# A change to a kernel

A Trainium2 kernel in raw Bass. Each change is traced through the code before it is run; then its result is given, and at the end why.

## The inputs

From the reference program:

~~~python
D_MODEL = 1024
BATCH = 1
SEQ = 512
DEPTH = 1
DEC_BATCH = 8
DEC_SEQ = 1
PAST_LEN = 4096
PAGE_SIZE = 128
N_HEADS_A = 4
DK_A = 128
DV_A = 256
MLSTM_CHUNK = 128
D_B = 1024
N_GROUPS_B = 4
DG_B = D_B // N_GROUPS_B
CHUNK_B = 128
D_FF = 2816
CONV_W = 3
EPS = 1e-6
P_IN = 2 * N_HEADS_A * DK_A + 2 * N_HEADS_A * DV_A + 2 * N_HEADS_A + 2 * D_B + 2 * D_MODEL
kernel_name = "hybrid_mlstm_gmlp_convffn_step"
_drawn_inputs = setup_inputs
def setup_inputs(seed: int = 0) -> dict:
    key = jax.random.key(seed)
    ks = jax.random.split(key, 24)
    nrm = jax.random.normal
    f32 = jnp.float32
    inp = {}
    inp['x_prompt'] = nrm(ks[0], (BATCH, SEQ, D_MODEL), f32)
    inp['x_sample'] = nrm(ks[1], (DEC_BATCH, DEC_SEQ, D_MODEL), f32)
    inp['state_mlstm_C'] = 0.5 * nrm(ks[2], (DEPTH, DEC_BATCH, N_HEADS_A, DV_A, DK_A), f32)
    inp['state_mlstm_n'] = 0.5 * nrm(ks[3], (DEPTH, DEC_BATCH, N_HEADS_A, DK_A), f32)
    inp['state_mlstm_m'] = nrm(ks[4], (DEPTH, DEC_BATCH, N_HEADS_A), f32)
    inp['state_ffn_conv'] = nrm(ks[5], (DEPTH, DEC_BATCH, CONV_W - 1, 2 * D_FF), f32)
    inp['w_in'] = nrm(ks[6], (DEPTH, D_MODEL, P_IN), f32) * D_MODEL ** -0.5
    inp['b_igate'] = -1.0 + 0.1 * nrm(ks[7], (DEPTH, N_HEADS_A), f32)
    inp['b_fgate'] = 3.0 + 0.1 * nrm(ks[8], (DEPTH, N_HEADS_A), f32)
    inp['g_norm1'] = 1.0 + 0.05 * nrm(ks[9], (DEPTH, D_MODEL), f32)
    inp['g_vnorm'] = 1.0 + 0.05 * nrm(ks[10], (DEPTH, D_B), f32)
    inp['w_spatial'] = 0.5 * nrm(ks[11], (DEPTH, N_GROUPS_B, CHUNK_B, CHUNK_B), f32) * CHUNK_B ** -0.5
    inp['b_spatial'] = 1.0 + 0.1 * nrm(ks[12], (DEPTH, N_GROUPS_B, CHUNK_B), f32)
    inp['w_branch_a'] = nrm(ks[13], (DEPTH, N_HEADS_A * DV_A, D_MODEL), f32) * (N_HEADS_A * DV_A) ** -0.5
    inp['w_branch_b'] = nrm(ks[14], (DEPTH, D_B, D_MODEL), f32) * D_B ** -0.5
    inp['w_out'] = nrm(ks[15], (DEPTH, D_MODEL, D_MODEL), f32) * D_MODEL ** -0.5
    inp['g_norm2'] = 1.0 + 0.05 * nrm(ks[16], (DEPTH, D_MODEL), f32)
    inp['w_up'] = nrm(ks[17], (DEPTH, D_MODEL, 2 * D_FF), f32) * D_MODEL ** -0.5
    inp['conv_w'] = nrm(ks[18], (DEPTH, CONV_W, 2 * D_FF), f32) * CONV_W ** -0.5
    inp['conv_b'] = 0.02 * nrm(ks[19], (DEPTH, 2 * D_FF), f32)
    inp['w_down'] = nrm(ks[20], (DEPTH, D_FF, D_MODEL), f32) * D_FF ** -0.5
    inp['g_final'] = 1.0 + 0.05 * nrm(ks[21], (D_MODEL,), f32)
    return inp
def setup_inputs(seed=0):
    import zlib
    import numpy as np
    out = dict(_drawn_inputs(seed))
    spreads = {}
    factors = {'conv_b': 4.364}
    for name, (base, spread) in spreads.items():
        noise = np.random.default_rng([zlib.crc32(name.encode()), seed]).standard_normal(out[name].shape)
        drawn = base * np.exp(spread * noise) if base else spread * noise
        out[name] = __import__('jax').numpy.asarray(drawn.astype(out[name].dtype))
    for name, factor in factors.items():
        out[name] = (out[name] * factor).astype(out[name].dtype)
    return out
~~~

## The kernel

This version passes the check below. Parts that the changes do not touch are left out, as marked.

~~~python
from contextlib import ExitStack
import concourse.bass as bass
from concourse import mybir
F32 = mybir.dt.float32
F32R = mybir.dt.float32r
ALU = mybir.AluOpType
ACT = mybir.ActivationFunctionType
AX_X = mybir.AxisListType.X
P = 128
D_MODEL, SEQ, NB = 1024, 512, 8
NH, DK, DV = 4, 128, 256
NG, D_FF, CONV_W = 4, 2816, 3
EPS = 1e-6
TOK = SEQ + NB
HALF = TOK // 2
KT = D_MODEL // P
NC = SEQ // P
FT = D_FF // P
DVA = DV + 1
BIG = -3.0e38
S_FIRST = 0
S_GATE = 2
S_VB = 1
S_Q = S_VB + 8
S_U = S_Q + NH
S_K = S_U + 8
S_V = S_K + NH
S_O = S_V + 8
S_BY = S_O + 8
S_AY = S_BY + 16
S_WO = S_AY + 16
S_UP = S_WO + 8
S_DN = S_UP + 2 * FT
DN_CUTS = (0, 8, 15, 22)
N_SLOTS = S_DN + 3 * KT
Y_DVE = 5
XN_AT = ((), (), (), (), (0, 1), (2, 3), (4, 5), (6, 7))
WARM = 10
GW = 64
W_CUTS = (0, 2, 4, 8)
B_VB, B_SP, B_K, B_V, B_UNIT = 0, 8, 16, 20, 28
ROWB = 2 * NH * DK
ROW = ROWB + 4 * NH
class At:
    def __init__(self, c, i=None, s=0):
        self.c, self.i, self.s = c, i, s
    def __call__(self, extra=0):
        return self.c + extra if self.i is None else self.i * self.s + (self.c + extra)
    def half(self, extra=0):
        return self.c // 2 + extra if self.i is None else self.i * (self.s // 2) + (self.c // 2 + extra)
    def plus(self, k):
        return At(self.c + k, self.i, self.s)
def hybrid_layer(nc, ins, outs):
    with ExitStack() as ctx:
        base = nc.sbuf_base + 64 - nc.sbuf_base % 64
        ARENA = 190528
        fence = ctx.enter_context(nc.sbuf_tensor("arena", [P, (ARENA + 64) // 4], F32))
        assert fence is not None
        def at(name, shape, offset, dt=F32):
            return nc.alloc_sbuf_tensor_at(name, shape, dt, offset=base + offset)
        def sb(name, shape, dt=F32):
            return ctx.enter_context(nc.sbuf_tensor(name, shape, dt))
        def sem(name):
            return ctx.enter_context(nc.semaphore(name))
        XB = KT * TOK * 4
# ... lines 66 to 103 left out
        LAST = (DN_CUTS[3] - DN_CUTS[2]) * P
# ... lines 105 to 108 left out
        x0 = at("x0", [P, KT, TOK], M0)
# ... lines 110 to 113 left out
        qT = at("qT", [P, NH, TOK], Q0)
# ... lines 115 to 117 left out
        G0 = Q0 + 16512
        ig = at("ig", [NH, TOK], G0)
        fg = at("fg", [NH, TOK], G0 + 2080)
        lf = at("lf", [NH, TOK], G0 + 4160)
        bcum = at("bcum", [NH, SEQ], G0 + 6240)
        mmax = at("mmax", [NH, SEQ], G0 + 8288)
        g3 = at("g3", [P, SEQ], G0 + 10336)
        lfe = at("lfe", [NH, TOK], G0 + 12384)
        nmm = at("nmm", [NH, SEQ], G0 + 14464)
        ghi = at("ghi", [32 + NH, TOK], G0 + 14464)
        glo = at("glo", [32 + NH, TOK], G0 + 12384)
        assert Q0 + 41152 <= 165952
        xres = at("xres", [P, KT, TOK], Q0)
        acth = at("acth", [P, FT, TOK], Q0, F32R)
        R0 = 165952
        raw = [at(f"raw{t}", [P, KT * P], R0 + 4096 * t) for t in range(2)]
        whi = [at(f"whi{t}", [P, KT * P], R0 + 8192 + 4096 * t, F32R) for t in range(2)]
        wlo = [at(f"wlo{t}", [P, KT * P], R0 + 16384 + 4096 * t, F32R) for t in range(2)]
        assert R0 + 24576 == ARENA
        ident = sb("ident", [P, P])
        ones = sb("ones", [P, P])
        maskmin = sb("maskmin", [P, P])
        sp_at = nc.sbuf_base + 64 - nc.sbuf_base % 64
        sp_place = sb("sp_place", [P, 4160 // 4])
        assert sp_place is not None
        row2 = nc.alloc_sbuf_tensor_at("row2", [P, ROWB], F32, offset=sp_at)
        ws = nc.alloc_sbuf_tensor_at("ws", [P, NG, P], F32, offset=sp_at)
        bs = nc.alloc_sbuf_tensor_at("bs", [P, NG, P], F32, offset=sp_at + 2048)
        state = sb("state", [P, NH, DVA])
        ftmp_at = nc.sbuf_base + 64 - nc.sbuf_base % 64
        ftmp_place = sb("ftmp_place", [P, 2 * TOK + 16])
        assert ftmp_place is not None
# ... lines 150 to 156 left out
        def st(name, shape, offset):
            return nc.alloc_sbuf_tensor_at(name, shape, F32, offset=stage_at + offset)
# ... lines 159 to 167 left out
        def spare(name, offset):
            return nc.alloc_sbuf_tensor_at(name, [P, P], F32, offset=sp_at + offset)
# ... lines 170 to 176 left out
        gb = sb("gb", [NH, 2])
# ... lines 178 to 194 left out
        cq = sb("cq", [P, KT])
        srt = sb("srt", [NB, 12, NH])
        nd = sb("nd", [P, 2, 3])
        out_ps = [ctx.enter_context(nc.psum_tensor(f"out{t}", [P, 2, 512], F32)) for t in range(2)]
        trp = [ctx.enter_context(nc.psum_tensor(f"trp{t}", [P, NC, P], F32)) for t in range(2)]
        aux = ctx.enter_context(nc.psum_tensor("aux", [P, 2, 512], F32))
        def gate_cols(t, part=0):
            return t[:, :].rearrange("p (k m) -> p k m", k=KT)[:, :, part * GW:(part + 1) * GW]
        def vb_slot(j):
            return At(S_FIRST + j if j < 2 else S_VB + j)
        def piece(q):
            return slice(W_CUTS[q] * P, W_CUTS[q + 1] * P)
        scratch = nc.dram_tensor("scratch", (NB, ROW), F32).ap()
        maxima = nc.dram_tensor("maxima", (NH, SEQ), F32).ap()
        s_x = [sem(f"x_loaded{k}") for k in range(KT)]
        s_fw = [[sem(f"first_w{t}_loaded{q}") for q in range(2)] for t in range(2)]
        s_fh = sem("first_w_hi")
        s_fl = sem("first_w_lo")
        s_g = sem("gains_loaded")
        s_const = sem("consts_loaded")
        s_cp = sem("spatial_consts_loaded")
        s_ws = sem("spatial_weights_loaded")
        s_ss = sem("sample_states_loaded")
        s_init = sem("consts_made")
        s_tri = sem("triangles_made")
        s_sq = sem("squares_ready")
        s_sum = sem("square_sum_ready")
        s_ss1 = sem("square_sum_broadcast")
        s_gr = sem("gate_rows_scaled")
        s_v0 = sem("first_vb_scaled")
        s_vbg = sem("vb_gelu_ready")
# ... lines 226 to 233 left out
        w_loaded = [sem(f"w_loaded{t}") for t in range(2)]
# ... lines 235 to 237 left out
        evac = [sem(f"bank_emptied{t}") for t in range(2)]
# ... lines 239 to 248 left out
        s_ln = sem("softplus_ready")
        s_grow = sem("gate_rows")
# ... lines 251 to 319 left out
        def evacuated(eng, n):
            eng.wait_ge(evac[n.c % 2], n.half(2))
        block = ctx.enter_context(nc.Block())
        @block.sync
        def _(sp):
            def load(n, src, width=KT * P):
                p = n.c % 2
                if n.c >= 2:
                    sp.wait_ge(w_lo, n(-1))
                sp.dma_start(raw[p][:, 0:width], src).then_inc(w_loaded[p], 16)
            def load_slots(first, last):
                with sp.Fori(0, (last - first) // 2) as i:
                    for t in range(2):
                        n = At(first + t, i, 2)
                        load(n, wp[n()])
                if (last - first) % 2:
                    load(At(last - 1), wp[last - 1])
            wp = ins["w_slots"]
            def first_load(t, q):
                sp.dma_start(raw[t][:, piece(q)], wp[1 + t][:, piece(q)])\
                    .then_inc(s_fw[t][q] if q < 2 else w_loaded[t], 16)
            sp.dma_start(gains[:, :, :], ins["gains"]).then_inc(s_g, 16)
            for q, after in ((0, (1, 2)), (1, (3, 4)), (2, (5, 6, 7))):
                first_load(0, q)
                first_load(1, q)
                for k in after:
                    sp.dma_start(x0[:, k, :], ins["x_all"][:, k, :]).then_inc(s_x[k], 16)
            load(At(S_GATE), wp[0])
            load_slots(3, S_K)
            sp.wait_ge(s_xn, KT)
            for b in range(4):
                sp.dma_start(c_ring[:, b, :, :], ins["C_state"][b]).then_inc(s_cl[b], 16)
                load(At(S_K + b), wp[S_K + b])
            load_slots(S_V, S_O)
            sp.wait_ge(s_scr, 16)
            sp.dma_start(sc[:, :, :], scratch[:, ROWB:ROW].unsqueeze(0).broadcast_to([P, NB, 4 * NH])).then_inc(s_scal, 16)
            def load_row(b):
                sp.dma_start(rows[b % 4][:, :], scratch[b:b + 1, 0:ROWB].broadcast_to([P, ROWB])).then_inc(s_bc[b % 4], 16)
            for b in range(3):
                load_row(b)
                load(At(S_O + b), wp[S_O + b])
            sp.wait_ge(tr_done, B_UNIT)
            load_row(3)
            load(At(S_O + 3), wp[S_O + 3])
            for b in range(NB):
                t = b % 4
                sp.wait_ge(s_cn, b + 2)
                sp.dma_start(outs["C_sample"][b], c_ring[:, t, :, :]).then_inc(s_cs[t], 16)
                load(At(S_O + 4 + b), wp[S_O + 4 + b])
                if b + 4 < NB:
                    load_row(b + 4)
                    sp.wait_ge(s_cs[t], 16)
                    sp.dma_start(c_ring[:, t, :, :], ins["C_state"][b + 4]).then_inc(s_cl[t], 16)
            load_slots(S_O + 4 + NB, S_DN)
            with sp.Fori(0, KT // 2) as i:
# ... lines 375 to 377 left out
            def store_y(a, j0, j1):
                h = slice(a * HALF, (a + 1) * HALF)
                sp.dma_start(outs["y"][:, j0:j1, h], y[:, j0:j1, h]).then_inc(s_yout, 16)
            sp.wait_ge(s_y, Y_DVE)
            store_y(0, 0, Y_DVE)
            sp.wait_ge(s_yp, KT - Y_DVE)
            store_y(0, Y_DVE, KT)
            for count, j0, j1 in ((2, 0, 2), (4, 2, 4), (Y_DVE, 4, Y_DVE)):
                sp.wait_ge(s_y, Y_DVE + count)
                store_y(1, j0, j1)
            sp.wait_ge(s_yout, 16 * 7)
        @block.scalar
        def _(act):
            def A(out, in_, func=ACT.Copy, **kw_):
                return act.activation(out, in_, func, **kw_)
            def split(n, width=KT * P):
                p = n.c % 2
                act.wait_ge(w_loaded[p], n.half(1) * 16)
                if n.c >= 2:
                    act.wait_ge(done, n())
                A(whi[p][:, 0:width], raw[p][:, 0:width]).then_inc(w_hi, 1)
            def ready(n):
                act.wait_ge(done, n(2))
            def apart():
                act.wait_ge(done, 1)
            def both(t):
                return t.rearrange("p (a b) -> p a b", a=2)
            def out2(n):
                return out_ps[n.c % 2][:, :, 0:HALF]
            def smp(n):
                return out_ps[n.c % 2][:, 1, HALF - NB:HALF]
            def table_of_sqrt():
                A(unused[:, :], eps[:, :], ACT.Sqrt)
            act.dma_start(x0[:, 0, :], ins["x_all"][:, 0, :]).then_inc(s_x[0], 16)
            act.dma_start(gb[:, :], ins["gate_b"]).then_inc(s_const, 16)
            act.wait_ge(s_init, 1)
            table_of_sqrt()
            def first_hi(t, q):
                if q < 2:
                    act.wait_ge(s_fw[t][q], 16)
                else:
                    act.wait_ge(w_loaded[t], 16)
                A(whi[t][:, piece(q)], raw[t][:, piece(q)]).then_inc(s_fh if q < 2 else w_hi, 1)
            act.wait_ge(s_g, 16)
            for k in range(KT):
                act.wait_ge(s_x[k], 16)
                A(xuh[:, k, :], x0[:, k, :], scale=gains[:, 0, k:k + 1]).then_inc(s_xuh, 1)
                if k in (0, 2, 4):
                    first_hi(0, k // 2)
                    first_hi(1, k // 2)
            for k in range(KT):
                if k == 4:
                    act.wait_ge(w_loaded[0], 32)
                    act.wait_ge(done, At(S_GATE)())
                    A(gate_cols(whi[0]), gate_cols(raw[0])).then_inc(w_hi, 1)
                    A(both(ftmp[0][:, :]), out2(At(S_FIRST))).then_inc(evac[0], 1)
                A(xsq[:, k, :], x0[:, k, :], ACT.Square).then_inc(s_sq, 1)
            split(At(S_VB + 2))
            ready(At(S_FIRST + 1))
            A(both(ftmp[1][:, :]), out2(At(S_FIRST + 1))).then_inc(evac[1], 1)
            act.wait_ge(s_ss1, 1)
            act.wait_ge(s_init, 1)
            A(both(rbc1[:, :]), aux[:, :, 0:HALF], ACT.Sqrt, bias=eps[:, :], scale=1.0 / D_MODEL).then_inc(s_std, 1)
            ready(At(S_GATE))
            A(both(glo[:, :]), out_ps[0][GW:GW + 32 + NH, :, 0:HALF])
            A(both(ghi[:, :]), out_ps[0][0:32 + NH, :, 0:HALF]).then_inc(evac[0], 1)
            def normed_hi(k):
                act.wait_ge(s_xr, k + 1)
                A(xh[:, k, :], x0[:, k, :], scale=gains[:, 0, k:k + 1]).then_inc(s_xh, 1)
            def vb_gelu(j):
                if j < 2:
                    act.wait_ge(s_v0, j + 1)
                else:
                    evacuated(act, vb_slot(j))
                A(gvs[:, j, :], ftmp[j % 2][:, SEQ:TOK], ACT.Gelu_apprx_tanh)
                act.drain()
                A(ftmp[j % 2][:, :], ftmp[j % 2][:, :], ACT.Gelu_apprx_tanh).then_inc(s_vbg, 1)
            for j in range(2, 8):
                split(At(S_VB + j + 1))
                if j == 2:
                    vb_gelu(0)
                vb_gelu(j - 1)
                for k in XN_AT[j]:
                    normed_hi(k)
                if j == 4:
                    act.wait_ge(s_gr, 1)
                    act.wait_ge(s_const, 16)
                    A(lfe[:, :], fg[:, :], ACT.Abs, bias=gb[:, 1:2])
                    act.drain()
                    A(lfe[:, :], lfe[:, :], ACT.Exp, scale=-1.0)
                if j == 5:
                    act.drain()
                    A(lfe[:, :], lfe[:, :], ACT.Ln, bias=ones[0:NH, 0:1]).then_inc(s_ln, 1)
            split(At(S_VB + 9))
            vb_gelu(7)
            def q_step(j):
                n = At(S_Q + j)
                if j == 2:
                    act.wait_ge(s_vsr, 1)
                    A(rv[:, :], rv[:, :], ACT.Sqrt, bias=eps[:, :], scale=1.0 / D_MODEL).then_inc(s_rv, 1)
                split(n.plus(2))
                ready(n)
                A(both(qT[:, j, :]), out2(n)).then_inc(evac[n.c % 2], 1)
            for j in range(NH):
                q_step(j)
            def u_step(i, t, first=False):
                n = At(S_U + t, i, 2)
                j = i * 2 + t
                split(n.plus(2))
                apart()
                ready(n)
                if first:
                    act.wait_ge(tr_done, B_VB + 7 + t)
                else:
                    act.wait_ge(s_hbl, i * 2 + (t - 1))
                A(us[:, j, :], smp(n), ACT.Gelu_apprx_tanh)
                A(both(ftmp[t][:, :]), out2(n), ACT.Gelu_apprx_tanh).then_inc(evac[n.c % 2], 1)
                apart()
                act.wait_ge(s_hbp, i * 2 + (t + 1))
                A(hbh[:, j, 0:SEQ], ftmp[t][:, 0:SEQ]).then_inc(s_hbh, 1)
# ... lines 498 to 511 left out
            def k_side(h):
                act.wait_ge(s_darg, h + 1)
                A(d_exp[:, :], d_arg[:, :], ACT.Exp).then_inc(s_de, 1)
                for c in range(NC):
                    a = A(wq[:, c * P:(c + 1) * P], nmb[:, h, c * P:(c + 1) * P], ACT.Exp, bias=mpb[:, c, h:h + 1])
                a.then_inc(s_wq, 1)
                A(k_tok[:, :, h, :], trp[h % 2][:, :, :]).then_inc(tre[h % 2], 1)
            for h in range(NH):
# ... lines 520 to 528 left out
                A(ks[:, h, :], smp(n), scale=DK ** -0.5)
                A(both(ftmp[h % 2][:, :]), out2(n), scale=DK ** -0.5).then_inc(evac[n.c % 2], 1)
            def v_side(i, t):
                b = At(B_V + t, i, 2)
                apart()
                act.wait_ge(tr_done, b(1))
                A(v_tok[:, :, i, t * P:(t + 1) * P], trp[t][:, :, :]).then_inc(tre[t], 1)
            def v_step(i, t, first=False):
                n = At(S_V + t, i, 2)
                if first and t == 0:
                    k_side(NH - 1)
                else:
                    v_side(i - 1 + t, 1 - t)
                split(n.plus(2))
                apart()
                ready(n)
                act.wait_ge(tr_done, At(B_V + t, i, 2)(-1))
                A(vs[:, :, i * 2 + t], smp(n))
                A(both(ftmp[t][:, :]), out2(n)).then_inc(evac[n.c % 2], 1)
            for t in range(2):
                v_step(0, t, True)
# ... lines 550 to 552 left out
            act.wait_ge(s_sg, 1)
            A(srt[:, 4:7, :], srt[:, 4:7, :], ACT.Exp).then_inc(s_sge, 1)
            with act.Fori(1, 4) as i:
                for t in range(2):
                    v_step(i, t)
            v_side(3, 1)
            def o_step(i, t):
# ... lines 560 to 569 left out
                ready(n)
                A(both(so[:, b, :]), out2(n), ACT.Sigmoid).then_inc(evac[n.c % 2], 1)
            with act.Fori(0, 2) as i:
                for t in range(4):
# ... lines 574 to 576 left out
            with act.Fori(0, NC) as c:
                for t in range(4):
# ... lines 579 to 583 left out
                    if t % 2 == 0:
                        ready(n)
                        if t == 0:
                            act.wait_ge(s_hal, 1)
                        A(both(ftmp[t // 2][:, :]), out2(n), ACT.Sigmoid).then_inc(evac[n.c % 2], 1)
                    apart()
                    act.wait_ge(s_p, c * 4 + (t + 2))
                    A(hah[:, 2 * t:2 * t + 2, bass.ds(c * P, P)], so[:, 2 * t:2 * t + 2, bass.ds(c * P, P)])\
                        .then_inc(s_hah, 1)
            with act.Fori(0, KT) as i:
                n = At(S_AY, i, 2)
                split(n.plus(2))
                A(both(ftmp[0][:, :]), out2(n), ACT.Sigmoid).then_inc(evac[n.c % 2], 1)
                split(n.plus(3))
                apart()
                act.wait_ge(s_ms, i + 1)
                A(mh[:, i, :], merged[:, i, :]).then_inc(s_mh, 1)
            with act.Fori(0, KT // 2) as i:
                for t in range(2):
# ... lines 603 to 605 left out
                    act.wait_ge(s_x1, i * 2 + (t + 1))
                    A(x2h[:, i * 2 + t, :], x1[:, i * 2 + t, :], scale=gains[:, 2, bass.ds(i * 2 + t, 1)]).then_inc(s_x2h, 1)
            def up_step(i, first=False, last=False):
                for t in range(2):
# ... lines 610 to 631 left out
            def split_last():
                n = At(N_SLOTS - 1)
                act.wait_ge(w_loaded[n.c % 2], n.half(1) * 16)
                act.wait_ge(s_nc, 2 * FT)
                A(whi_last[:, :], raw[n.c % 2][:, 0:LAST]).then_inc(s_wh, 1)
            def dn_tile(i, t, last=False):
                for s in range(3):
                    n = At(S_DN + 3 * t + s, i, 6)
                    w = (3 * t + s + 2) % 3
                    split(n.plus(2), (DN_CUTS[w + 1] - DN_CUTS[w]) * P)
                if last:
                    split_last()
                dn_result(i, t)
            def dn_result(i, t):
                j = i * 2 + t
                apart()
                act.wait_ge(s_x2f, j + 1)
                act.wait_ge(s_accf, j + 1)
                A(sqa[:, :], x1[:, j, :], ACT.Square).then_inc(s_sqf, 1)
                A(xg[:, j, :], x1[:, j, :], scale=gains[:, 3, bass.ds(j, 1)])
# ... lines 652 to 658 left out
            for a in range(2):
                h = slice(a * HALF, (a + 1) * HALF)
                act.wait_ge(s_x2f, KT + a)
                A(sqa[:, h], x1[:, KT - 1, h], ACT.Square).then_inc(s_sqf, 1)
                A(xg[:, KT - 1, h], x1[:, KT - 1, h], scale=gains[:, 3, KT - 1:KT]).then_inc(s_xg, 1)
                act.wait_ge(s_ssf, a + 1)
                A(rbcf[:, h], aux[:, a, 0:HALF], ACT.Sqrt, bias=eps[:, :], scale=1.0 / D_MODEL).then_inc(s_stdf, 1)
                act.wait_ge(s_rf, a + 1)
                A(aux[:, a, 0:HALF], rbcf[:, h]).then_inc(s_rp, 1)
# ... lines 668 to 671 left out
        def _(dve):
            TT, TS, STT = dve.tensor_tensor, dve.tensor_scalar, dve.scalar_tensor_tensor
            def low(n, width=KT * P):
                p = n.c % 2
                dve.wait_ge(w_hi, n(1))
                TT(wlo[p][:, 0:width], raw[p][:, 0:width], whi[p][:, 0:width].bitcast(F32), ALU.subtract)\
                    .then_inc(w_lo, 1)
            def ready(n):
                dve.wait_ge(done, n(2))
            def both(t):
                return t.rearrange("p (a b) -> p a b", a=2)
            def out2(n):
                return out_ps[n.c % 2][:, :, 0:HALF]
            dve.memset(eps[:, :], EPS).then_inc(done, 1)
            dve.memset(mrun[:, :], 0.0).then_inc(s_init, 1)
            dve.memset(ones[:, :], 1.0).then_inc(evac[0], 1)
            dve.memset(nd[:, :, :], 0.0).then_inc(evac[1], 1)
            dve.memset(srt[:, :, :], 0.0).then_inc(tre[0], 1)
            dve.memset(dm[:, :, :, :], 0.0).then_inc(tre[1], 1)
            dve.memset(state[:, :, :], 0.0).then_inc(s_st, 1)
            def first_low(t, q):
                if q < 2:
                    dve.wait_ge(s_fh, 2 * q + t + 1)
                else:
                    dve.wait_ge(w_hi, t + 1)
                TT(wlo[t][:, piece(q)], raw[t][:, piece(q)], whi[t][:, piece(q)].bitcast(F32), ALU.subtract)\
                    .then_inc(s_fl if q < 2 else w_lo, 1)
            dve.wait_ge(s_g, 16)
            for k in range(KT):
# ... lines 701 to 721 left out
            def normed_low(k):
                dve.wait_ge(s_xh, k + 1)
                STT(xl[:, k, :], x0[:, k, :], gains[:, 0, k:k + 1], xh[:, k, :].bitcast(F32),
                    ALU.mult, ALU.subtract).then_inc(s_xn, 1)
            def scaled_vb(j):
                n = vb_slot(j)
                ready(n)
                if j >= 2:
                    dve.wait_ge(tr_done, B_VB + j - 1)
                TT(both(ftmp[j % 2][:, :]), out2(n), both(rbc1[:, :]), ALU.mult).then_inc(evac[n.c % 2], 1)
            def first_scaled(t):
                evacuated(dve, At(S_FIRST + t))
                TT(ftmp[t][:, :], ftmp[t][:, :], rbc1[:, :], ALU.mult).then_inc(s_v0, 1)
            def gate_rows():
                evacuated(dve, At(S_GATE))
                TT(ghi[:, :], ghi[:, :], glo[:, :], ALU.add)
                dve.drain()
                for at0, rows_ in ((0, ig), (32, fg)):
                    o = TT(rows_[:, :], ghi[at0:at0 + NH, :], rbc1[at0:at0 + NH, :], ALU.mult)
                o.then_inc(s_gr, 1)
            def gate_cumsums():
                dve.wait_ge(s_const, 16)
                TS(ig[:, :], ig[:, :], gb[:, 0:1], None, ALU.add)
                dve.wait_ge(s_ln, 1)
                TS(lf[:, :], fg[:, :], gb[:, 1:2], 0.0, ALU.add, ALU.min)
                dve.drain()
                TT(lf[:, :], lf[:, :], lfe[:, :], ALU.subtract)
                dve.drain()
                for c in range(NC):
                    s = slice(c * P, (c + 1) * P)
                    dve.tensor_tensor_scan(bcum[:, s], ones[0:NH, :], lf[:, s], 0.0, ALU.mult, ALU.add)
            def gate_maxima():
                dve.wait_ge(s_mp, 1)
                dve.drain()
                TT(g3[0:NH, :], ig[:, 0:SEQ], bcum[:, :], ALU.subtract)
                for c in range(NC):
                    s, e = slice(c * P, (c + 1) * P), (c + 1) * P
                    dve.drain()
                    dve.tensor_tensor_scan(mmax[:, s], g3[0:NH, s], g3[0:NH, s], mrun[:, c:c + 1], ALU.max, ALU.max)
                    dve.drain()
                    TT(mrun[:, c + 1:c + 2], bcum[:, e - 1:e], mmax[:, e - 1:e], ALU.add)
                    TS(g3[32:32 + NH, s], g3[0:NH, s], mmax[:, e - 1:e], None, ALU.subtract)
            def gate_outputs():
                dve.wait_ge(s_tri, 1)
                dve.drain()
                STT(g3[64:64 + NH, :], bcum[:, :], -1.0, mmax[:, :], ALU.mult, ALU.subtract)
                TS(nmm[:, :], mmax[:, :], -1.0, None, ALU.mult).then_inc(s_nmm, 1)
                last = mmax[:, :].rearrange("h (c t) -> h c t", c=NC)[:, :, P - 1]
                dve.drain()
                TT(bcum[:, 0:NC], mrun[:, 0:NC], last, ALU.subtract)
                dve.drain()
                i4 = ident[0:NH, 0:NH].unsqueeze(1).broadcast_to([NH, NC, NH])
                TT(dm[:, 0, :, :], bcum[:, 0:NC].unsqueeze(2).broadcast_to([NH, NC, NH]), i4, ALU.mult)
                TT(dm[:, 1, :, :], mrun[:, 0:NC].unsqueeze(2).broadcast_to([NH, NC, NH]), i4, ALU.mult)\
                    .then_inc(s_grow, 1)
            def vb_side(j):
                dve.wait_ge(tr_done, B_VB + j + 1)
                dve.tensor_copy(g_tok[:, :, j * P:(j + 1) * P], trp[j % 2][:, :, :]).then_inc(tre[j % 2], 1)
            def vb_step(j):
                scaled_vb(j - 1)
                if j == 3:
                    vb_side(0)
                low(At(S_VB + j + 1))
                if j == 3:
                    vb_side(1)
                    gate_rows()
                if j == 4:
                    vb_side(2)
                for k in XN_AT[j]:
                    normed_low(k)
                if j >= 4:
                    vb_side(j - 1)
            first_scaled(0)
            low(At(S_VB + 3))
            first_scaled(1)
            for j in range(3, 8):
                vb_step(j)
            scaled_vb(7)
            low(At(S_VB + 9))
            vb_side(7)
            dve.wait_ge(s_vbg, KT)
            TT(ssq[:, :, :], gvs[:, :, :], gvs[:, :, :], ALU.mult)
            dve.drain()
            dve.tensor_reduce(cq[:, :], ssq[:, :, :].rearrange("p f b -> p b f"), AX_X, ALU.add).then_inc(s_ssm, 1)
            low(At(S_Q + 2))
            gate_cumsums()
            low(At(S_Q + 3))
            gate_maxima()
            dve.wait_ge(s_vss, 1)
            dve.tensor_reduce(rv[:, 0:NC], acct[:, :, :], AX_X, ALU.add)
            dve.wait_ge(s_ssk, 1)
            dve.tensor_copy(rv[:, NC:NC + NB], aux[:, 1, 80:88]).then_inc(s_vsr, 1)
            dve.wait_ge(s_rv, 1)
            dve.reciprocal(rv[:, :], rv[:, :])
            low(At(S_Q + 4))
            gate_outputs()
            low(At(S_Q + 5))
            dve.wait_ge(s_cp, 48)
            dve.drain()
            def v_stage(i, t):
                cols = bass.ds(i * 2 * P + t * P, P) if not isinstance(i, int) else slice((i * 2 + t) * P, (i * 2 + t + 1) * P)
                for c in range(NC):
                    o = STT(vst[t][:, c, :], g_tok[:, c, cols], rv[:, c:c + 1], gvrow[:, cols], ALU.mult, ALU.mult)
                o.then_inc(s_vst, 1)
            def u_step(i, t, last=False):
                n = At(S_U + t, i, 2)
                j = i * 2 + t
                low(n.plus(2))
                b = At(B_SP + t, i, 2)
                dve.wait_ge(tr_done, b(1))
                TT(trp[t][:, :, :], trp[t][:, :, :],
                   bs[:, i, :].unsqueeze(1).broadcast_to([P, NC, P]), ALU.add)
                dve.drain()
                evacuated(dve, n)
                TT(ftmp[t][:, 0:SEQ], ftmp[t][:, 0:SEQ], trp[t][:, :, :].rearrange("p c t -> p (c t)"), ALU.mult)\
                    .then_inc(s_hbp, 1)
                if not last:
                    v_stage(i + t, 1 - t)
                dve.wait_ge(s_hbh, j + 1)
                TT(hbl[:, j, 0:SEQ], ftmp[t][:, 0:SEQ], hbh[:, j, 0:SEQ].bitcast(F32), ALU.subtract).then_inc(s_hbl, 1)
                dve.nop().then_inc(tre[t], 1)
# ... lines 843 to 863 left out
            def k_side(h):
# ... lines 865 to 874 left out
                dve.wait_ge(s_wq, h + 1)
                TT(qT[:, h, 0:SEQ], qT[:, h, 0:SEQ], wq[:, :], ALU.mult).then_inc(s_auxu, 1)
            for h in range(NH):
                if h >= 1:
# ... lines 879 to 881 left out
            R = lambda r: srt[:, r, :]
# ... lines 883 to 935 left out
            def o_step(i, t):
                cm, b = c_ring[:, t, :, :], i * 4 + t
                dve.wait_ge(s_cl[t], i * 16 + 16)
                dve.wait_ge(s_tq, b + 1)
                dve.tensor_reduce(hs[:, b, :], tq[t % 2][:, :, :], AX_X, ALU.add)
                dve.wait_ge(s_kv, b + 1)
                for f in range(KT):
                    o = STT(cm[:, f, :], cm[:, f, :], sc[:, b, f // 2:f // 2 + 1], kv[:, f, :], ALU.mult, ALU.add)
                o.then_inc(s_cn, 1)
                low(At(S_O + t + 2, i, 4))
# ... lines 946 to 958 left out
            with dve.Fori(0, NC) as c:
                for t in range(4):
# ... lines 961 to 975 left out
                    if t % 2 == 1:
# ... lines 977 to 980 left out
                        TT(both(merged[:, c * 2 + t // 2, :]), both(ftmp[t // 2][:, :]), out2(n), ALU.mult)\
                            .then_inc(evac[n.c % 2], 1)
                    dve.wait_ge(s_hah, c * 4 + (t + 2))
                    TT(hal[part], so[part], hah[part].bitcast(F32), ALU.subtract).then_inc(s_hal, 1)
            with dve.Fori(0, KT) as i:
# ... lines 986 to 988 left out
                evacuated(dve, n.plus(-1))
                TT(both(ftmp[0][:, :]), both(ftmp[0][:, :]), out2(n), ALU.mult).then_inc(evac[n.c % 2], 1)
                dve.drain()
                TT(merged[:, i, :], merged[:, i, :], ftmp[0][:, :], ALU.add).then_inc(s_ms, 1)
# ... lines 993 to 996 left out
            with dve.Fori(0, KT // 2) as i:
                for t in range(2):
                    n = At(S_WO + t, i, 2)
                    j = i * 2 + t
                    ready(n)
                    TT(both(x1[:, j, :]), out2(n), both(xres[:, j, :]), ALU.add).then_inc(evac[n.c % 2], 1)
                    dve.drain()
                    dve.nop().then_inc(s_x1, 1)
# ... lines 1005 to 1008 left out
            def hidden_low(i):
                dve.wait_ge(s_ah, i + 1)
                TT(actl[:, i, :], silu[:, :], acth[:, i, :].bitcast(F32), ALU.subtract).then_inc(s_al, 1)
            def up_step(i, first=False, last=False):
                for t in range(2):
# ... lines 1014 to 1023 left out
                    if not first:
                        dve.wait_ge(s_nc, i * 2 + (t - 1))
                    TT(both(up[t][:, 2:2 + TOK]), out2(n), both(rbc2[:, :]), ALU.mult).then_inc(evac[n.c % 2], 1)
                    dve.drain()
                    dve.nop().then_inc(s_up, 1)
# ... lines 1029 to 1047 left out
            def low_last():
                dve.wait_ge(s_wh, 1)
                TT(wlo_last[:, :], raw[(N_SLOTS - 1) % 2][:, 0:LAST], whi_last[:, :].bitcast(F32), ALU.subtract)\
                    .then_inc(s_wl, 1)
            def dn_tile(i, t, last=False):
# ... lines 1053 to 1060 left out
                o = out_ps[bank][:, :, 0:HALF]
                TT(both(x1[:, j, :]), o, both(x1[:, j, :]), ALU.add).then_inc(evac[bank], 1)
                dve.drain()
                dve.nop().then_inc(s_x2f, 1)
# ... lines 1065 to 1072 left out
            for a in range(2):
# ... lines 1074 to 1083 left out
                for j in range(Y_DVE):
                    if j == 1:
                        dve.wait_ge(s_rp, a + 1)
                    TT(y[:, j, h], xg[:, j, h], rbcf[:, h] if j == 0 else aux[:, a, 0:HALF], ALU.mult).then_inc(s_y, 1)
        @block.gpsimd
        def _(pool):
# ... lines 1090 to 1100 left out
            for k in range(KT):
                pool.tensor_tensor(x0[:, k, :], x0[:, k, :], rbc1[:, :], ALU.mult).then_inc(s_xr, 1)
            pool.memset(acct[:, :, :], 0.0).then_inc(s_mp, 1)
            pool.dma_start(ws[:, :, :], ins["w_sT"]).then_inc(s_ws, 16)
            pool.dma_start(gvrow[:, :], ins["g_vrow"].broadcast_to([P, D_MODEL])).then_inc(s_cp, 16)
            pool.dma_start(bs[:, :, :].rearrange("p g t -> p (g t)"), ins["b_s"].broadcast_to([P, NG * P])).then_inc(s_cp, 16)
            pool.dma_start(w00[:, :], ins["w_s00"].broadcast_to([P, NG])).then_inc(s_cp, 16)
            pool.wait_ge(s_ws, 16)
            pool.affine_select(out=ws[:, :, :], in_=ws[:, :, :], compare_op=ALU.is_ge, fill=0.0, base=0,
                               pattern=[[0, NG], [1, P]], channel_multiplier=-1).then_inc(s_tri, 1)
            def squares(jt, t):
                pool.wait_ge(tre[t], jt.half(2))
                g = g_tok[:, :, bass.ds(jt() * P, P)]
                pool.tensor_tensor(sqt[:, :, :], g, g, ALU.mult)
                pool.drain()
                pool.tensor_tensor(acct[:, :, :], acct[:, :, :], sqt[:, :, :], ALU.add)
                pool.drain()
# ... lines 1118 to 1157 left out
            def stage_unit(c, t, first=False):
                if not (first and t < 2):
                    pool.wait_ge(s_unit, c * 4 + (t - 1))
                span = bass.ds(c * P, P) if not isinstance(c, int) else slice(c * P, (c + 1) * P)
                pool.tensor_copy(sds[t % 2][:, :], sd[:, t, c, :])
                pool.tensor_copy(qs[t % 2][:, :], qT[:, t, span])
                pool.tensor_tensor(kw[t % 2][:, :], k_tok[:, c, t, :], wlast[:, c, t:t + 1].broadcast_to([P, P]), ALU.mult)\
                    .then_inc(s_stg, 1)
# ... lines 1166 to 1212 left out
            def MM(*a, **k):
                return pe.matmul(*a, **k)
# ... lines 1215 to 1234 left out
            def transposes(b, evn, vb=None):
                if vb is None:
                    evacuated(pe, evn)
                else:
                    pe.wait_ge(s_vbg, vb + 1)
                pe.wait_ge(tre[b.c % 2], b.half(1))
                for c in range(NC):
                    m = pe.transpose(trp[b.c % 2][:, c, :], ftmp[b.c % 2][:, c * P:(c + 1) * P], ident[:, :])
                m.then_inc(tr_done, 1)
            def square_sums():
                pe.wait_ge(s_sum, 1)
                for a in range(2):
                    m = MM(aux[:, a, 0:HALF], ones[:, :], xsum[:, a * HALF:(a + 1) * HALF], start=True, stop=True)
                m.then_inc(s_ss1, 1)
            def vb_transposes(j):
                transposes(At(B_VB + j), None, vb=j)
# ... lines 1251 to 1254 left out
                def part(t, k, wt, x):
                    for a in range(2):
                        m = MM(out_ps[t][:, a, 0:HALF], wt[:, k * P:(k + 1) * P], x[:, k, a * HALF:(a + 1) * HALF],
                               start=k == 0 and wt is whi[t] and x is xuh, stop=k == KT - 1 and wt is wlo[t])
                    return m
                def piece_ready(t, k, first, rest):
                    if k in (0, 2):
                        pe.wait_ge(first, k + t + 1)
                    if k == 4:
                        pe.wait_ge(rest, t + 1)
# ... lines 1265 to 1284 left out
            def gate_tile():
                pe.wait_ge(w_lo, At(S_GATE)(1))
                pe.wait_ge(evac[0], At(S_GATE).half(1))
                for k in range(KT):
                    for x in (xuh, xul):
                        for a in range(2):
                            m = MM(out_ps[0][:, a, 0:HALF], whi[0][:, k * P:(k + 1) * P], x[:, k, a * HALF:(a + 1) * HALF],
                                   start=k == 0 and x is xuh, stop=k == KT - 1 and x is xul)
                    if k == 5:
                        square_sums()
                m.then_inc(done, 1)
# ... lines 1296 to 1302 left out
            def v_sums():
                pe.wait_ge(s_ssm, 1)
                MM(aux[:, 1, 80:88], ones[:, :], cq[:, :], start=True, stop=True).then_inc(s_ssk, 1)
# ... lines 1306 to 1309 left out
            def spatial(i, t):
                b = At(B_SP + t, i, 2)
                pe.wait_ge(s_vst, i * 2 + (t + 1))
                pe.wait_ge(tre[t], b.half(1))
                for c in range(NC):
                    m = MM(trp[t][:, c, :], vst[t][:, c, :], ws[:, i, :], start=True, stop=True)
                m.then_inc(tr_done, 1)
            def gate_columns():
                pe.wait_ge(s_grow, 1)
                for c in range(NC):
                    pe.transpose(aux[:, 0, c * P:(c + 1) * P], g3[:, c * P:(c + 1) * P], ident[:, :])
                MM(aux[:, 1, 0:32], ones[0:NH, :], dm[:, :, :, :].rearrange("k a c h -> k (a c h)"), start=True, stop=True)
                MM(aux[0:NB, 1, 64:68], ig[:, SEQ:TOK], ident[0:NH, 0:NH], start=True, stop=True)
                MM(aux[0:NB, 1, 68:72], lf[:, SEQ:TOK], ident[0:NH, 0:NH], start=True, stop=True).then_inc(s_gcd, 1)
# ... lines 1324 to 1330 left out
            def k_side(h):
                evacuated(pe, At(S_K + h))
                if h == 0:
                    pe.wait_ge(s_gcol, 1)
                else:
                    pe.wait_ge(s_auxu, h)
                for c in range(NC):
                    s = slice(c * P, (c + 1) * P)
                    MM(aux[:, 0, s], ftmp[h % 2][:, s], qT[:, h, s], start=True, stop=True)
                transposes(At(B_K + h), At(S_K + h))
            for h in range(NH):
                tile(At(S_K + h), xh, xl, mid=(lambda: k_side(h - 1)) if h >= 1 else None)
            def sample_rows():
                pe.wait_ge(s_auxu, NH)
                for h in range(NH):
                    pe.transpose(aux[0:NB, 0, h * P:(h + 1) * P], ks[:, h, :], ident[:, :])
                    m = pe.transpose(aux[0:NB, 1, h * P:(h + 1) * P], qT[:, h, SEQ:TOK], ident[:, :])
                m.then_inc(s_rowd, 1)
# ... lines 1349 to 1359 left out
            def unit_products(c, t, first=False):
                b = At(B_UNIT + t, c, 4)
                pe.wait_ge(s_stg, c * 4 + (t + 1))
                pe.wait_ge(tre[t % 2], b.half(1))
                pe.wait_ge(s_st, c * 4 + (t + 1))
                num = trp[t % 2][:, :, :].rearrange("p a b -> p (a b)")[:, 0:DVA]
                if not first:
                    MM(num, qs[t % 2][:, :], state[:, t, :], start=True, stop=False)
                MM(num, sds[t % 2][:, :], v_tok[:, c, t, :], start=first, stop=True).then_inc(s_num, 1)
                MM(aux[:, 0, 0:DVA], kw[t % 2][:, :], v_tok[:, c, t, :], start=True, stop=True).then_inc(s_unit, 1)
            def unit_transposes(c, t):
                b = At(B_UNIT + t, c, 4)
                pe.wait_ge(tre[t % 2], b.half(2))
                for a in range(2):
                    m = pe.transpose(aux[:, 1, a * P:(a + 1) * P], hn[t % 2][:, a * P:(a + 1) * P], ident[:, :])
                m.then_inc(s_ht, 1)
            pe.wait_ge(s_hbl, 9)
            def by_tile(c, t, first=False):
                xs = (xh, xl) if t % 2 == 0 else (hbh, hbl)
                tile(At(S_BY + t, c, 4), *xs, mid_at=1, mid=lambda: unit_products(c, t, first),
                     end=lambda: unit_transposes(c, t))
# ... lines 1381 to 1394 left out
            def norm_sums(ready, count, signal):
                pe.wait_ge(ready, count)
                for a in range(2):
                    m = MM(aux[:, a, 0:HALF], ones[:, :], acc[:, a * HALF:(a + 1) * HALF], start=True, stop=True)
                m.then_inc(signal, 1)
# ... lines 1400 to 1404 left out
            def dn_pair(i, first=False, count=6):
                for s in range(count):
                    t, q = s // 3, s % 3
                    bank = (S_DN + t) % 2
                    n = At(S_DN + s, i, 6)
                    if first and s < 3:
                        pe.wait_ge(s_al, FT - 1 if q < 2 else FT)
                    tile(n, acth, actl, k0=DN_CUTS[q], nk=DN_CUTS[q + 1] - DN_CUTS[q], bank=bank,
                         use=At(S_DN + t, i, 2).half(1), start=q == 0, stop=q == 2)
            def first_sums():
                pe.wait_ge(s_sqs, 1)
                MM(aux[:, 0, 0:HALF], ones[:, :], sqa[:, 0:HALF], start=True, stop=True).then_inc(s_ssf, 1)
# ... lines 1417 to 1446 left out
_OUTS = {
# ... lines 1448 to 1451 left out
def kernel(**inputs):
# ... lines 1453 to 1457 left out
    def slot(w, c):
        return w[:, c:c + P].reshape(KT, P, P).transpose(1, 0, 2).reshape(P, KT * P)
# ... lines 1460 to 1476 left out
    x_all = np.concatenate([a["x_prompt"][0], a["x_sample"][:, 0]], axis=0).T.reshape(KT, P, TOK)
# ... lines 1478 to 1492 left out
    feed, ins, outs = {}, {}, {}
    for name, v in arrays.items():
        v = np.ascontiguousarray(v)
        feed[f"in_{name}"] = v
        ins[name] = nc.dram_tensor(f"in_{name}", v.shape, mybir.dt.from_np(v.dtype), kind="ExternalInput").ap()
    for name, shape in _OUTS.items():
        outs[name] = nc.dram_tensor(f"out_{name}", shape, F32, kind="ExternalOutput").ap()
# ... lines 1500 to 1516 left out
~~~

## The check

Each version is built for the chip and then run in the instruction-level simulator with its race detector on. The run must end, and the outputs must be finite and agree with the reference within bounds. A version can fail by a data race, a semaphore race, a deadlock, NaN or inf, wrong values, a read of memory that it has not written, or a refusal by the build. The simulator fills memory that was never written with NaN and refuses most reads of bytes that still belong to an earlier tile.

## Change 1, to the kernel above

~~~diff
--- before.py
+++ after.py
@@ -131,6 +131,7 @@
         acth = at("acth", [P, FT, TOK], Q0, F32R)
         R0 = 165952
         raw = [at(f"raw{t}", [P, KT * P], R0 + 4096 * t) for t in range(2)]
+        raw_pair = at("raw_pair", [P, 2, KT * P], R0)
         whi = [at(f"whi{t}", [P, KT * P], R0 + 8192 + 4096 * t, F32R) for t in range(2)]
         wlo = [at(f"wlo{t}", [P, KT * P], R0 + 16384 + 4096 * t, F32R) for t in range(2)]
         assert R0 + 24576 == ARENA
@@ -207,7 +208,7 @@
         scratch = nc.dram_tensor("scratch", (NB, ROW), F32).ap()
         maxima = nc.dram_tensor("maxima", (NH, SEQ), F32).ap()
         s_x = [sem(f"x_loaded{k}") for k in range(KT)]
-        s_fw = [[sem(f"first_w{t}_loaded{q}") for q in range(2)] for t in range(2)]
+        s_fw = [sem(f"first_pair_loaded{q}") for q in range(2)]
         s_fh = sem("first_w_hi")
         s_fl = sem("first_w_lo")
         s_g = sem("gains_loaded")
@@ -335,15 +336,20 @@
                 if (last - first) % 2:
                     load(At(last - 1), wp[last - 1])
             wp = ins["w_slots"]
-            def first_load(t, q):
-                sp.dma_start(raw[t][:, piece(q)], wp[1 + t][:, piece(q)])\
-                    .then_inc(s_fw[t][q] if q < 2 else w_loaded[t], 16)
+            def first_load(q):
+                sp.dma_start(raw_pair[:, :, piece(q)], wp[1:3, :, piece(q)].rearrange("t p c -> p t c")).then_inc(s_fw[q], 16)
+            def load_x(k):
+                sp.dma_start(x0[:, k, :], ins["x_all"][:, k, :]).then_inc(s_x[k], 16)
             sp.dma_start(gains[:, :, :], ins["gains"]).then_inc(s_g, 16)
-            for q, after in ((0, (1, 2)), (1, (3, 4)), (2, (5, 6, 7))):
-                first_load(0, q)
-                first_load(1, q)
-                for k in after:
-                    sp.dma_start(x0[:, k, :], ins["x_all"][:, k, :]).then_inc(s_x[k], 16)
+            first_load(0)
+            first_load(1)
+            load_x(3)
+            load_x(4)
+            for t in range(2):
+                sp.dma_start(raw[t][:, piece(2)], wp[1 + t][:, piece(2)]).then_inc(w_loaded[t], 16)
+            for k in range(5, KT):
+                load_x(k)
+            sp.dma_start(gb[:, :], ins["gate_b"]).then_inc(s_const, 16)
             load(At(S_GATE), wp[0])
             load_slots(3, S_K)
             sp.wait_ge(s_xn, KT)
@@ -408,13 +414,13 @@
                 return out_ps[n.c % 2][:, 1, HALF - NB:HALF]
             def table_of_sqrt():
                 A(unused[:, :], eps[:, :], ACT.Sqrt)
-            act.dma_start(x0[:, 0, :], ins["x_all"][:, 0, :]).then_inc(s_x[0], 16)
-            act.dma_start(gb[:, :], ins["gate_b"]).then_inc(s_const, 16)
+            for k in range(3):
+                act.dma_start(x0[:, k, :], ins["x_all"][:, k, :]).then_inc(s_x[k], 16)
             act.wait_ge(s_init, 1)
             table_of_sqrt()
             def first_hi(t, q):
                 if q < 2:
-                    act.wait_ge(s_fw[t][q], 16)
+                    act.wait_ge(s_fw[q], 16)
                 else:
                     act.wait_ge(w_loaded[t], 16)
                 A(whi[t][:, piece(q)], raw[t][:, piece(q)]).then_inc(s_fh if q < 2 else w_hi, 1)
@@ -459,25 +465,23 @@
                 vb_gelu(j - 1)
                 for k in XN_AT[j]:
                     normed_hi(k)
-                if j == 4:
-                    act.wait_ge(s_gr, 1)
-                    act.wait_ge(s_const, 16)
-                    A(lfe[:, :], fg[:, :], ACT.Abs, bias=gb[:, 1:2])
-                    act.drain()
-                    A(lfe[:, :], lfe[:, :], ACT.Exp, scale=-1.0)
-                if j == 5:
-                    act.drain()
-                    A(lfe[:, :], lfe[:, :], ACT.Ln, bias=ones[0:NH, 0:1]).then_inc(s_ln, 1)
             split(At(S_VB + 9))
             vb_gelu(7)
+            act.wait_ge(s_gr, 1)
+            act.wait_ge(s_const, 16)
+            A(lfe[:, :], fg[:, :], ACT.Abs, bias=gb[:, 1:2])
+            act.drain()
+            A(lfe[:, :], lfe[:, :], ACT.Exp, scale=-1.0)
+            act.drain()
+            A(lfe[:, :], lfe[:, :], ACT.Ln, bias=ones[0:NH, 0:1]).then_inc(s_ln, 1)
             def q_step(j):
                 n = At(S_Q + j)
+                split(n.plus(2))
+                ready(n)
+                A(both(qT[:, j, :]), out2(n)).then_inc(evac[n.c % 2], 1)
                 if j == 2:
                     act.wait_ge(s_vsr, 1)
                     A(rv[:, :], rv[:, :], ACT.Sqrt, bias=eps[:, :], scale=1.0 / D_MODEL).then_inc(s_rv, 1)
-                split(n.plus(2))
-                ready(n)
-                A(both(qT[:, j, :]), out2(n)).then_inc(evac[n.c % 2], 1)
             for j in range(NH):
                 q_step(j)
             def u_step(i, t, first=False):
@@ -784,7 +788,6 @@
                 low(At(S_VB + j + 1))
                 if j == 3:
                     vb_side(1)
-                    gate_rows()
                 if j == 4:
                     vb_side(2)
                 for k in XN_AT[j]:
@@ -798,6 +801,7 @@
                 vb_step(j)
             scaled_vb(7)
             low(At(S_VB + 9))
+            gate_rows()
             vb_side(7)
             dve.wait_ge(s_vbg, KT)
             TT(ssq[:, :, :], gvs[:, :, :], gvs[:, :, :], ALU.mult)
@@ -807,13 +811,13 @@
             gate_cumsums()
             low(At(S_Q + 3))
             gate_maxima()
+            low(At(S_Q + 4))
             dve.wait_ge(s_vss, 1)
             dve.tensor_reduce(rv[:, 0:NC], acct[:, :, :], AX_X, ALU.add)
             dve.wait_ge(s_ssk, 1)
             dve.tensor_copy(rv[:, NC:NC + NB], aux[:, 1, 80:88]).then_inc(s_vsr, 1)
             dve.wait_ge(s_rv, 1)
             dve.reciprocal(rv[:, :], rv[:, :])
-            low(At(S_Q + 4))
             gate_outputs()
             low(At(S_Q + 5))
             dve.wait_ge(s_cp, 48)
~~~

### Trace

**1. Diff in order.**
- Arena: adds `raw_pair` [P, 2, 1024] F32 at R0.
- Semaphores: `s_fw` shrinks from four to two, one per pair piece.
- Sync queue: pieces 0 and 1 come as pair loads. Piece 2 stays one load per tile on `w_loaded[t]`. The queue loads `x0` for k = 3..7 and now `gb` (`s_const`).
- Scalar queue: loads `x0` for k = 0..2; `first_hi` waits on `s_fw[q]`.
- Scalar: Abs/Exp/Ln on `lfe` move from vb steps 4 and 5 to after `vb_gelu(7)`. In `q_step(2)` the `rv` square root moves after split and evacuation.
- Vector: `gate_rows()` moves from vb step 3 to after `low(At(S_VB + 9))`; `low(At(S_Q + 4))` moves before the `s_vss` wait.

**2. Does `raw_pair` cover exactly raw0 and raw1?** `raw{t}` starts at R0 + 4096·t and holds 1024·4 = 4096 bytes. `raw_pair` row t starts at R0 + t·4096, so its 8192 bytes end at R0 + 8192, where `whi0` begins. Piece 0 is columns 0..255, piece 1 columns 256..511, piece 2 columns 512..1023. The destination `raw_pair[:, :, piece(q)]` has partitions in dim 0, then t with a step of 1024 elements, within its own 2048-element row. The Trainium skill's SBUF page takes partitions from dim 0 alone, and this pattern respects that. The source `wp[1:3, :, piece(q)].rearrange("t p c -> p t c")` gives the same [128, 2, 256] from DRAM, slots 1 and 2, as the old `wp[1 + t]` did.

**3. Do the waits match the loads?** `s_fw[0]` gets 16 from one DMA and `first_hi(0,0)` and `first_hi(1,0)` both wait 16; likewise `s_fw[1]` at k = 2. One DMA per semaphore means 16 is its full count, for both halves. Piece 2: `w_loaded[0]` reaches 16, then `load(At(S_GATE))` brings it to 32, and the gate cast waits 32. That load is issued after `w_lo >= 1`, which follows `first_low(0,2)`, which follows `w_hi >= 1`, which follows `w_loaded[0] >= 16`. So two DMAs never share `w_loaded[0]` in flight. The `s_fh` order is still (0,0), (1,0), (0,1), (1,1), the counts 1..4 in `first_low`.

**4. Inputs on new queues.** Each of k = 0..7 is loaded once: 0, 1, 2 on scalar, 3..7 on sync, each with its own `s_x[k]`. Scalar waits `s_x[k]` before casting. For `gb`, both readers, Abs and the `ig` bias, keep `act.wait_ge(s_const, 16)` and `dve.wait_ge(s_const, 16)`. The DMA is issued before the sync queue's first `w_lo` wait, so it cannot be stuck behind consumers.

**5. Could the later gate chain deadlock?** Scalar: `split(At(S_VB + 9))` raises `w_hi`, `vb_gelu(7)` waits `evacuated(act, vb_slot(7))`, then `s_gr`. Vector: `scaled_vb(7)`, `low(slot 10)`, `gate_rows`, `vb_side(7)`. `scaled_vb(7)` depends on tile 8; its low part was made in `vb_step(6)`. `low(10)` needs the split preceding `vb_gelu(7)`. `gate_rows` needs only `evac[0] >= 3` from slot 2. So `s_gr` comes without anything behind Abs. `vb_side(7)` then needs the eighth transpose, behind `s_vbg >= 8`, raised before Abs. No cycle.

**6. After Ln.** Vector runs `low(S_Q + 2)`, slot 11, before `gate_cumsums`. It needs the split in `q_step(0)`, after Ln on scalar, which needs only the already given `s_gr` and the `s_const` of the `gb` load. That split waits `done >= 11`, tile 9 complete; its weights' low part came in `vb_step(7)`. `gate_cumsums` then finds `s_ln` raised.

**7. Does `q_step(2)` meet vector's new order?** Scalar: `split(13)` waits `done >= 13`, tile 11, whose low part preceded `gate_cumsums`; `ready(11)`, evacuation, then `s_vsr`. Vector: `low(13)` waits `w_hi >= 14`, now raised before the `s_vsr` wait; then it raises `s_vsr` and waits `s_rv`. With only one side moved there would be a cycle: vector waiting for a split behind `s_vsr`, which it had not raised. Both moved, so the order agrees. `s_ssk` comes from `v_sums`, whose `s_ssm` was raised before `low(11)`. Its exact call site is left out, but formerly `s_vsr` had to come before `split(13)`, so it could not follow tile 13. `q_step(3)` splits 14 after `rv`, and `low(14)` still follows `gate_outputs`.

**8. Are the gate bytes still good when read later?** `glo` shares G0 + 12384 with `lfe`; Abs, its next printed writer, waits `s_gr`, raised by the last `gate_rows` instruction, after a drain that follows the read of `glo`. `ghi` shares G0 + 14464 with `nmm`, written only in `gate_outputs`, later on vector. `mmax` ends at G0 + 10336 and `g3` at G0 + 12384, so neither reaches them. Buffers in omitted allocation lines cannot be checked, which leaves some risk for the now longer-lived `ghi`.

**9. `rbc1`, `ig`, `fg`.** `scaled_vb(7)`, just before `gate_rows`, reads `rbc1` too, so it is needed until nearly the same point. The pool only reads it in `x0` multiplications. `gate_rows` writes `ig` and `fg` later; their first readers are Abs (after `s_gr`) and `gate_cumsums`. The drain after the `s_vbg` wait separates the writes from that vector reader.

**10. Small hazards on one engine.** Scalar keeps a drain between Abs and Exp and another between Exp and Ln. Vector waits `s_ln` before reading `lfe`, and `rv` is read by scalar behind `s_vsr` and rewritten behind `s_rv`. The `ready(n)` before the `qT` copy still stands, and the square root still precedes `q_step(3)`. Operands and functions are unchanged, so no engine rule is newly tested.

**11. Weighing.** No fault is found in the printed lines. The riskiest new access is the late `gate_rows` read of `ghi` and `glo`, closed for printed aliases by `act.wait_ge(s_gr, 1)` before Abs and by the drains on vector before `nmm`. The riskiest new wait is `s_vsr` in `q_step(2)`, closed by `low(At(S_Q + 4))` moving ahead of `s_vss` on vector. The forecast is a pass, with unseen arena placements as the remaining doubt.

Verdict before the run: it passes the check (chance of passing: 84 in 100).

### Result

The version read memory that it had not written, or went out of bounds.

~~~text
RuntimeError: Attempt to read data for sbuf tensor raw0_111 (id: 69) accessed memory that's potentially conflicting with
  - raw_pair_113 (line 60, 
~~~

## Trying a fix

The message, cut after "raw_pair_113 (line 60,", refuses a read of `raw0` because its bytes conflict with `raw_pair`. Change 1 allocates `raw_pair` at R0 over 8192 bytes, while `raw0` covers R0 to R0 + 4096 and `raw1` the next 4096. `first_load(0)` writes piece 0 of both slots through `raw_pair`; `first_hi` waits `s_fw[0]` and then reads the same bytes through `raw[0]`. The wait and addresses agree, as step 2 computed, but a different tensor wrote those bytes. The same slip awaits `raw[1]`, piece 1 and the reads of `raw` in `first_low`. A repair must give writer and readers one tensor. Making `raw[t]` a view of `raw_pair` at the allocation mends every reader and keeps the paired loads.

~~~diff
--- before.py
+++ after.py
@@ -131,6 +131,6 @@
         acth = at("acth", [P, FT, TOK], Q0, F32R)
         R0 = 165952
-        raw = [at(f"raw{t}", [P, KT * P], R0 + 4096 * t) for t in range(2)]
         raw_pair = at("raw_pair", [P, 2, KT * P], R0)
+        raw = [raw_pair[:, t, :] for t in range(2)]
         whi = [at(f"whi{t}", [P, KT * P], R0 + 8192 + 4096 * t, F32R) for t in range(2)]
         wlo = [at(f"wlo{t}", [P, KT * P], R0 + 16384 + 4096 * t, F32R) for t in range(2)]
~~~

All printed loads and reads of the raw slots now name `raw_pair`, with unchanged addresses, so the refused read has a matching owner. The views accept the printed column slices and the `rearrange` in `gate_cols`; no space or semaphore count changes. The risks are a left-out line that uses a tensor-only property of `raw[t]`, another tensor over these bytes, or a fault in the moved gate chain that the early stop hid. A pass is likely. Chance of passing: 85 in 100.

The patched version passed the check.

The run confirms that one tensor for the paired loads and their readers satisfies the check, and the moved gate chain passes with it; the patched version was not run on a chip. The patch only quiets the check: addresses, loads and waits are those of the failing version. It gives up no part of the change, and the one line mends both slots. The worry about left-out uses of `raw[t]` did not come true. Step 2 computed only the addresses; it was step 3 that matched the wait.

## Why change 1 failed

The stated check decides: it "refuses most reads of bytes that still belong to an earlier tile". Before the change, `first_load` wrote `raw[t]` itself, the tensor that the casts read.

On a chip (not run) only the checker objects: both names give the same addresses, and `act.wait_ge(s_fw[q], 16)` waits for the DMA's full count, at which the Trainium skill's DMA page says all data has landed.

The trace in hindsight. Step 2 went wrong. It asked "Does `raw_pair` cover exactly raw0 and raw1?", got the bytes right, and took equal addresses as enough. It did not ask under which name the bytes were written before each read.

What would have shown it is the pairing of the write `raw_pair[:, :, piece(q)]` with the read `raw[t][:, piece(q)]`. Both names came from separate `at(...)` calls, each of which makes its own tensor through `nc.alloc_sbuf_tensor_at`. Step 3 then proved that the load is ordered before the cast, which is true but does not change the owner.

Step 11 fell with it, naming the late `gate_rows` read as the riskiest access; the patched version keeps that read and passes. Step 9's "The pool only reads it" covers printed lines only, since part of the pool block is omitted. Step 4 calls Abs and the `ig` bias both readers of `gb`, but `TS(lf[:, :], fg[:, :], gb[:, 1:2], 0.0, ALU.add, ALU.min)` is a third, behind the same `dve.wait_ge(s_const, 16)`. Step 7's "With only one side moved there would be a cycle" is true only if vector alone moves. With scalar alone moved, vector raises `s_vsr` before `low(At(S_Q + 4))`, and scalar's `split` needs nothing behind `s_vsr`. Step 11 has the same slip where it calls the `s_vsr` wait closed by vector's move. Step 10's "Operands and functions are unchanged" holds for the moved compute instructions but not for the pair loads, whose destination is the new `raw_pair`. The deciding steps that hold are 3, 5 and 6.

To carry over. When a change adds a second allocated tensor over bytes of existing ones, pair every write with its reads by tensor name as well as by address. In this checker, most reads through one tensor of bytes last written through another are refused, even when the addresses match and a semaphore orders the two. Sharing bytes is not itself the fault: `lfe` takes over the bytes of `glo` and is written under its own name before it is read.
